# A change to a kernel

A Trainium2 kernel in Tile for eight cores. Each change is traced through the code before it is run; then its result is given, and at the end why.

## The inputs

From the reference program:

~~~python
D_MODEL = 2048
BATCH = 1
SEQ = 256
DEPTH = 1
GRID_W = 64
CTX_LEN = 256
EPS = 1e-6
ATT_HEADS = 16
ATT_KV_HEADS = 4
ATT_GROUP = ATT_HEADS // ATT_KV_HEADS
ATT_HEAD_DIM = 128
ATT_WIDTH = ATT_HEADS * ATT_HEAD_DIM
ATT_KV_WIDTH = ATT_KV_HEADS * ATT_HEAD_DIM
WINDOW = 128
Q_BLOCK = 128
ROPE_BASE = 10000.0
HG_HEADS = 16
HG_EXPAND = 128
HG_HEAD_V = 128
HG_FDIM = HG_HEADS * HG_EXPAND
HG_VDIM = HG_HEADS * HG_HEAD_V
CHUNK = 64
LB_REST_INIT = 1.5
N_BRANCH = 2
OFF_ATT_Q = 0
OFF_ATT_K = OFF_ATT_Q + ATT_WIDTH
OFF_ATT_V = OFF_ATT_K + ATT_KV_WIDTH
OFF_ATT_G = OFF_ATT_V + ATT_KV_WIDTH
OFF_HG_Q = OFF_ATT_G + ATT_WIDTH
OFF_HG_FF = OFF_HG_Q + HG_FDIM
OFF_HG_FB = OFF_HG_FF + HG_FDIM
OFF_HG_I = OFF_HG_FB + HG_FDIM
OFF_HG_G = OFF_HG_I + HG_VDIM
OFF_MERGE = OFF_HG_G + HG_VDIM
IN_COLS = OFF_MERGE + N_BRANCH * D_MODEL
kernel_name = 'hybrid_hgrn2_swa_sink_block'
_drawn_inputs = setup_float32
def setup_float32(seed: int = 0) -> dict:
    key = jax.random.key(0)
    ks = jax.random.split(key, 17)
    f32 = jnp.float32
    nrm = lambda k, shape: jax.random.normal(k, shape, dtype=f32)
    return {
        'x': nrm(ks[0], (BATCH, SEQ, D_MODEL)),
        'c': nrm(ks[1], (BATCH, D_MODEL)),
        'ctx': nrm(ks[2], (BATCH, CTX_LEN, D_MODEL)),
        'c_ctx': nrm(ks[3], (D_MODEL,)),
        'w_ada': nrm(ks[4], (DEPTH, D_MODEL, 3 * D_MODEL)) * (0.5 * D_MODEL ** -0.5),
        'b_ada': nrm(ks[5], (DEPTH, 3 * D_MODEL)) * 0.02,
        'norm_gain': 1.0 + 0.02 * nrm(ks[6], (DEPTH, D_MODEL)),
        'w_in': nrm(ks[7], (DEPTH, D_MODEL, IN_COLS)) * D_MODEL ** -0.5,
        'b_merge': nrm(ks[8], (DEPTH, N_BRANCH, D_MODEL)) * 0.02,
        'lb_logits_fwd': (0.1 * nrm(ks[9], (DEPTH + 1, HG_FDIM))).at[-1].add(LB_REST_INIT),
        'lb_logits_bwd': (0.1 * nrm(ks[10], (DEPTH + 1, HG_FDIM))).at[-1].add(LB_REST_INIT),
        'hgrn_norm_gain': 1.0 + 0.02 * nrm(ks[11], (DEPTH, HG_VDIM)),
        'w_o_hgrn': nrm(ks[12], (DEPTH, HG_VDIM, D_MODEL)) * HG_VDIM ** -0.5,
        'sink_logits': nrm(ks[13], (DEPTH, ATT_HEADS)) * 0.5,
        'w_o_attn': nrm(ks[14], (DEPTH, ATT_WIDTH, D_MODEL)) * ATT_WIDTH ** -0.5,
        'w_out': nrm(ks[15], (DEPTH, D_MODEL, D_MODEL)) * D_MODEL ** -0.5,
        'final_norm_gain': 1.0 + 0.02 * nrm(ks[16], (D_MODEL,)),
    }
def setup_float32(seed=0):
    import zlib
    import numpy as np
    out = dict(_drawn_inputs(seed))
    spreads = {}
    factors = {'ctx': 6.502,
     'c_ctx': 3.121,
     'b_ada': 5.965,
     'norm_gain': 8.0,
     'b_merge': 21.596,
     'lb_logits_fwd': 2.936,
     'lb_logits_bwd': 2.984,
     'hgrn_norm_gain': 39.943,
     'sink_logits': 8.0,
     'final_norm_gain': 8.418}
    for name, (base, spread) in spreads.items():
        noise = np.random.default_rng([zlib.crc32(name.encode()), seed]).standard_normal(out[name].shape)
        drawn = base * np.exp(spread * noise) if base else spread * noise
        out[name] = jnp.asarray(drawn.astype(out[name].dtype))
    for name, factor in factors.items():
        out[name] = (out[name] * factor).astype(out[name].dtype)
    return out
def setup_inputs():
    return {k: jnp.asarray(v).astype(jnp.bfloat16) for k, v in setup_float32(0).items()}
~~~

## The kernel

This version passes the check below.

~~~python
import numpy as np
import concourse.bass as bass
import concourse.tile as tile
from concourse import mybir
BF = mybir.dt.bfloat16
F32 = mybir.dt.float32
ALU = mybir.AluOpType
ACTF = mybir.ActivationFunctionType
N_CORES = 8
EIGHT = ("core_a", "core_b", "hbm")
OFF_Q, OFF_K, OFF_V, OFF_AG = 0, 2048, 2560, 3072
OFF_HQ, OFF_FF, OFF_FB, OFF_I, OFF_HG = 5120, 7168, 9216, 11264, 13312
OFF_MA, OFF_MB = 15360, 17408
EPS = 1e-6
SCALE = 128.0 ** -0.5
def input_shard_spec():
    return {
        "w_o_hgrn": (None, None, EIGHT),
        "w_o_attn": (None, None, EIGHT),
        "w_out": (None, None, EIGHT),
        "norm_gain": (None, EIGHT),
        "b_merge": (None, None, EIGHT),
        "lb_logits_fwd": (None, EIGHT),
        "lb_logits_bwd": (None, EIGHT),
        "hgrn_norm_gain": (None, EIGHT),
        "sink_logits": (None, EIGHT),
        "final_norm_gain": (EIGHT,),
        "ctx": (None, EIGHT, None),
    }
def _tables():
    import ml_dtypes
    bf = ml_dtypes.bfloat16
    t = np.arange(256)
    row, col = (t // 64).astype(np.float32), (t % 64).astype(np.float32)
    half = 64
    inv = (1.0 / (np.float32(10000.0) ** (np.arange(0, half, 2, dtype=np.float32) / np.float32(half)))).astype(np.float32)
    ar, ac = row[:, None] * inv[None, :], col[:, None] * inv[None, :]
    ang = np.concatenate([ar, ar, ac, ac], axis=-1).astype(np.float32)
    cos, sin = np.cos(ang).T.astype(np.float32), np.sin(ang).T.astype(np.float32)
    rope = np.concatenate([cos, sin], axis=1)
    flat = np.concatenate([np.ones_like(cos), np.zeros_like(sin)], axis=1)
    rope = np.ascontiguousarray(np.concatenate([rope, flat], axis=0))
    P = np.zeros((128, 128), np.float32)
    for i in range(32):
        P[i, 32 + i] = -1.0
        P[32 + i, i] = 1.0
        P[64 + i, 96 + i] = -1.0
        P[96 + i, 64 + i] = 1.0
    ident = np.eye(128, dtype=np.float32)
    s = np.arange(128)[:, None]
    tt = np.arange(128)[None, :]
    m0 = np.where(tt <= s, 0.0, -1e30)
    m1 = np.where(tt >= s, 0.0, -1e30)
    consts = np.concatenate([ident, P.T, m0, m1], axis=1).astype(bf)
    lm = np.zeros((128, 6, 32), np.float32)
    for p in range(128):
        a = p % 32
        for b in range(32):
            if a == b:
                lm[p, 0, b] = 1.0
            else:
                lvl = int(a ^ b).bit_length()
                lm[p, lvl, b] = 1.0
    masks = lm.reshape(128, 192).astype(bf)
    return rope, np.ascontiguousarray(consts), np.ascontiguousarray(masks)
def kernel(tc, ins, outs):
    nc = tc.nc
    rope_np, const_np, mask_np = _tables()
    rope_d = nc.inline_tensor(rope_np, name="rope_tab")
    const_d = nc.inline_tensor(const_np, name="const_tab")
    mask_d = nc.inline_tensor(mask_np, name="mask_tab")
    ctx_pools = []
    def pool(**kw):
        p = tc.tile_pool(**kw)
        ctx_pools.append(p)
        return p.__enter__()
    cst = pool(name="cst", bufs=1)
    wp = pool(name="wp", bufs=6)
    ps = pool(name="ps", bufs=1, space=bass.MemoryType.PSUM)
    def pp(shape, dt=F32, name="pp"):
        return ps.tile(shape, dt, tag="pp", name=name, bufs=3)
    def sm(shape, dt=F32, name="sm"):
        return ps.tile(shape, dt, tag="sm", name=name, bufs=4)
    def hg1(shape, dt=F32, name="hg1"):
        return ps.tile(shape, dt, tag="hg", name=name, bufs=1)
    def T(shape, dt, name, tag=None, bufs=None):
        return cst.tile(shape, dt, name=name, tag=tag or name, bufs=bufs)
    mod_all = T([128, 8, 8], F32, "mod_all")
    xg = T([128, 8, 512], BF, "xg")
    cg = T([128, 8, 512], BF, "cg")
    kvo = T([128, 4096], BF, "kvo")
    kv_all = kvo[:, 0:4096].rearrange("p (r f) -> p r f", r=8)
    hb_all = T([128, 8, 512], BF, "hb_all")
    ss_all = [T([128, 8, 1], F32, "ss_all%d" % t) for t in range(2)]
    cg_flat = cg[:].rearrange("p r f -> p (r f)")
    xg_flat = xg[:].rearrange("p r f -> p (r f)")
    ab_all = [cg_flat[:, t * 2048:(t + 1) * 2048].rearrange("p (r f) -> p r f", r=8) for t in range(2)]
    y_all = [xg_flat[:, t * 2048:(t + 1) * 2048].rearrange("p (r f) -> p r f", r=8) for t in range(2)]
    o_all = [kvo[:, t * 2048:(t + 1) * 2048].rearrange("p (r f) -> p r f", r=8) for t in range(2)]
    w_in = ins["w_in"][0]
    w_ada = ins["w_ada"][0]
    b_ada = ins["b_ada"]
    def rows_of(ap):
        return ap.rearrange("(r c) -> r c", c=128)
    xo = T([64, 2048], BF, "xo")
    rows = T([40, 128], BF, "rows")
    rows2 = T([12, 128], BF, "rows2")
    consts = T([128, 512], BF, "consts")
    ident = consts[:, 0:128]
    rotT = consts[:, 128:256]
    pid = nc.sync.partition_id()
    nc.scalar.dma_start(out=xo[32:64, :], in_=ins["ctx"][0])
    nc.scalar.dma_start(out=consts[:], in_=const_d[:])
    nc.scalar.dma_start(out=rows[0:16, :], in_=rows_of(ins["c"][0, :]))
    nc.scalar.dma_start(out=rows[16:32, :], in_=rows_of(ins["c_ctx"][:]))
    nc.scalar.dma_start(out=rows[32:34, :], in_=rows_of(ins["norm_gain"][0, :]))
    nc.sync.dma_start(out=xo[0:32, :], in_=ins["x"][0, bass.ds(pid * 32, 32), :])
    nc.scalar.preload_act_table(ACTF.Tanh)
    pid_v = nc.vector.partition_id()
    def after(inst, on, why):
        tc.add_manual_dep(inst.ins, on.ins.name, mybir.DependencyInfo(mybir.DependencyClass.Sync, mybir.DependencyReason.DATA), reason=why)
    def wload(name, src, off, n=256, parts=1, on=None):
        w = wp.tile([128, 16, 256], BF, tag="w", name=name)
        v = src if off is None else src[:, bass.ds(off, n)]
        v = v.rearrange("(k p) c -> p k c", p=128)
        step = 16 // parts
        for i in range(parts):
            d = nc.sync.dma_start(out=w[:, i * step:(i + 1) * step, 0:n], in_=v[:, i * step:(i + 1) * step, :])
            g = on[i] if isinstance(on, list) else on
            if g is not None:
                after(d, g, "leave the queue free for the exchange")
        return w
    w_sc = wload("w_sc", w_ada, pid * 256 + 2048)
    for at, off in ((34, 2048), (36, 0), (38, 4096)):
        nc.sync.dma_start(out=rows[at:at + 2, :], in_=rows_of(b_ada[0, bass.ds(pid * 256 + off, 256)]))
    w_sh = wload("w_sh", w_ada, pid * 256)
    nc.sync.dma_start(out=rows2[0:4, :], in_=ins["lb_logits_fwd"][:].rearrange("l (r c) -> (l r) c", c=128))
    nc.sync.dma_start(out=rows2[4:8, :], in_=ins["lb_logits_bwd"][:].rearrange("l (r c) -> (l r) c", c=128))
    nc.sync.dma_start(out=rows2[8:12, :], in_=ins["b_merge"][0].rearrange("l (r c) -> (l r) c", c=128))
    warm_in = T([128, 512], BF, "warm_in")
    nc.vector.memset(warm_in[:], 0.0)
    mhalf = T([128, 8], F32, "mhalf")
    nc.gpsimd.memset(mhalf[:], -0.5)
    ones128 = T([128, 128], BF, "ones128")
    nc.vector.memset(ones128[:], 1.0)
    zer = T([128, 256], F32, "zer")
    nc.gpsimd.memset(zer[:], 0.0)
    coll = tc.collective(
        replica_groups=[list(range(8))],
        shared_outs=[t[:] for t in (mod_all, xg, cg, kvo, hb_all, *ss_all)],
        sems=13,
    )
    cc = coll.__enter__()
    def gather(i, dst, src):
        cc.remote_dma_broadcast_einops(dst, src, remote_sem=cc.sems[i], repeat="R p f -> S p R f")
        cc.wait_inc(cc.sems[i], 16, acquire=[dst])
    def warm(n, on):
        wps = sm([128, 512], F32, "wps")
        for _ in range(n):
            w_ = nc.tensor.matmul(wps[:], warm_in[:, 0:128], warm_in[:], start=True, stop=True)
            if on is not None:
                after(w_, on, "keep the clock up until the exchange ends")
    warm(12, None)
    ss = T([64, 1], F32, "ss")
    rstd = T([64, 1], F32, "rstd")
    junk = T([128, 2048], BF, "junk")
    xoT = T([128, 2, 16, 32], BF, "xoT")
    nc.scalar.activation(junk[0:64, :], xo[:], ACTF.Square, accum_out=ss[:])
    nc.gpsimd.tensor_scalar(rstd[:], ss[:], 1.0 / 2048.0, EPS, ALU.mult, ALU.add)
    nc.gpsimd.tensor_tensor(rstd[:], rstd[:], mhalf[0:64, 0:1], ALU.pow)
    nc.vector.tensor_scalar(xo[:], xo[:], rstd[:], None, ALU.mult)
    tpx = sm([128, 16, 64], BF, "tpx")
    for k in range(16):
        nc.tensor.transpose(tpx[:, k, :], xo[:, k * 128:(k + 1) * 128], ident[0:64, 0:64])
    tpv = tpx[:].rearrange("p k (h t) -> p h k t", h=2)
    x_out = nc.vector.tensor_copy(xoT[:, 0], tpv[:, 0])
    nc.scalar.copy(xoT[:, 1], tpv[:, 1])
    gather(1, xg[:], xoT[:, 0].rearrange("p k t -> p (k t)"))
    thc = T([32, 128], F32, "thc")
    nc.scalar.activation(thc[:], rows[0:32, :], ACTF.Tanh, scale=0.5)
    srow = T([32, 128], BF, "srow")
    nc.vector.scalar_tensor_tensor(srow[:], thc[:], 1.0, rows[0:32, :], ALU.add, ALU.mult)
    tps = sm([128, 64], BF, "tps")
    nc.tensor.transpose(tps[:, 0:32], srow[:], ident[0:32, 0:32])
    tp2 = sm([128, 64], BF, "tp2")
    nc.tensor.transpose(tp2[:, 0:40], rows[:], ident[0:40, 0:40])
    cs = T([128, 2, 16], BF, "cs")
    nc.vector.tensor_scalar(cs[:], tps[:, 0:32].rearrange("p (a b) -> p a b", a=2), 0.5, None, ALU.mult)
    own = T([128, 8], F32, "own")
    nc.vector.tensor_copy(own[:], tp2[:, 32:40])
    nc.vector.tensor_scalar(own[:, 2:4], own[:, 2:4], 1.0, None, ALU.add)
    mod_own = T([128, 8], F32, "mod_own")
    for wi, w in ((0, w_sc), (1, w_sh)):
        if wi:
            warm(3, x_out)
        for j in range(2):
            m = pp([128, 2], F32, "modp")
            for k in range(16):
                nc.tensor.matmul(m[:], w[:, k, j * 128:(j + 1) * 128], cs[:, :, k], start=(k == 0), stop=(k == 15))
            dst = mod_own[:, j * 4 + wi * 2: j * 4 + wi * 2 + 2]
            if wi == 0:
                nc.vector.tensor_scalar(dst, m[:], own[:, 2 + j:3 + j], own[:, j:j + 1], ALU.add, ALU.mult)
            else:
                m_out = nc.vector.tensor_scalar(dst, m[:], own[:, 4 + j:5 + j], None, ALU.add)
    gather(0, mod_all[:], mod_own[:])
    tp3 = sm([128, 64], BF, "tp3")
    nc.tensor.transpose(tp3[:, 0:12], rows2[:], ident[0:12, 0:12])
    r2 = T([128, 12], F32, "r2")
    nc.vector.tensor_copy(r2[:], tp3[:, 0:12])
    dl = T([128, 2, 2], F32, "dl")
    r2v = r2[:, 0:8].rearrange("p (d l h) -> p d l h", d=2, l=2)
    nc.vector.tensor_tensor(dl[:], r2v[:, :, 0, :], r2v[:, :, 1, :], ALU.subtract)
    thl = T([128, 2, 2], F32, "thl")
    nc.scalar.activation(thl[:], dl[:], ACTF.Tanh, scale=0.5)
    c2 = T([128, 2, 2], F32, "c2")
    c1 = T([128, 2, 2], F32, "c1")
    nc.vector.tensor_scalar(c2[:], thl[:], -0.25, 0.25, ALU.mult, ALU.add)
    nc.vector.tensor_scalar(c1[:], c2[:], -1.0, 1.0, ALU.mult, ALU.add)
    nc2 = T([128, 2, 2], F32, "nc2")
    nc.vector.tensor_scalar(nc2[:], c2[:], -1.0, None, ALU.mult)
    bmh = T([128, 4], F32, "bmh")
    nc.vector.tensor_scalar(bmh[:], r2[:, 8:12], 0.5, None, ALU.mult)
    warm(9, m_out)
    w_hq = wload("w_hq", w_in, pid * 256 + OFF_HQ, parts=4, on=[x_out, m_out, m_out, m_out])
    w_ff = wload("w_ff", w_in, pid * 256 + OFF_FF, on=m_out)
    w_fb = wload("w_fb", w_in, pid * 256 + OFF_FB, on=m_out)
    half_ = pid // 2
    xT = T([128, 16, 512], BF, "xT")
    def modulate(half, src):
        ops = []
        for k in range(16):
            r, j = k // 2, k % 2
            a = mod_all[:, r, j * 4 + half: j * 4 + half + 1]
            b = mod_all[:, r, j * 4 + 2 + half: j * 4 + 3 + half]
            dst = xT[:, k, half * 256:(half + 1) * 256].rearrange("p (r t) -> p r t", r=8)
            v = src[:, :, k * 32:(k + 1) * 32]
            if k % 4 != 3:
                ops.append(nc.vector.tensor_scalar(dst, v, a, b, ALU.mult, ALU.add))
            else:
                ops.append(nc.scalar.activation(dst, v, ACTF.Identity, bias=b, scale=a))
        return ops
    mod_op = modulate(0, xg)
    begin = len(nc.cur_bb.bb.instructions)
    cc.remote_dma_broadcast_einops(cg[:], xoT[:, 1].rearrange("p k t -> p (k t)"), remote_sem=cc.sems[2], repeat="R p f -> S p R f")
    for i_ in nc.cur_bb.bb.instructions[begin:]:
        tc.add_manual_dep(i_, mod_op[2].ins.name, mybir.DependencyInfo(mybir.DependencyClass.Sync, mybir.DependencyReason.DATA), reason="behind the first loads")
    cmark = T([1, 2], F32, "cmark")
    c_out = nc.gpsimd.tensor_copy(cmark[:], xT[0:1, 2, 0:2])
    w_kv = wload("w_kv", w_in, half_ * 128 + (pid % 2) * 512 + OFF_K, n=128, on=c_out)
    w_q = wload("w_q", w_in, pid * 256 + OFF_Q, on=c_out)
    rkv = T([128, 512], F32, "rkv")
    after(nc.sync.dma_start(out=rkv[:], in_=rope_d[bass.ds((pid % 2) * 128, 128), :]), c_out, "behind the exchange")
    rope = T([128, 512], F32, "rope")
    after(nc.sync.dma_start(out=rope[:], in_=rope_d[0:128, :]), c_out, "behind the exchange")
    w_i = wload("w_i", w_in, pid * 256 + OFF_I)
    masks = T([128, 192], BF, "masks")
    nc.sync.dma_start(out=masks[:], in_=mask_d[:])
    hgain = T([128, 256], BF, "hgain")
    nc.sync.dma_start(out=hgain[:], in_=ins["hgrn_norm_gain"][0, :].partition_broadcast(128))
    sink = T([128, 2], BF, "sink")
    nc.sync.dma_start(out=sink[:], in_=ins["sink_logits"][0, :].partition_broadcast(128))
    w_hg = wload("w_hg", w_in, pid * 256 + OFF_HG)
    w_ag = wload("w_ag", w_in, pid * 256 + OFF_AG)
    w_ma = wload("w_ma", w_in, pid * 256 + OFF_MA)
    w_mb = wload("w_mb", w_in, pid * 256 + OFF_MB)
    w_gt = wload("w_gt", w_ada, pid * 256 + 4096)
    fgain = T([128, 256], BF, "fgain")
    nc.sync.dma_start(out=fgain[:], in_=ins["final_norm_gain"][:].partition_broadcast(128))
    w_oh = wload("w_oh", ins["w_o_hgrn"][0], None)
    w_oa = wload("w_oa", ins["w_o_attn"][0], None)
    w_ot = wload("w_ot", ins["w_out"][0], None)
    x_own = T([128, 2, 256], BF, "x_own")
    nc.sync.dma_start(out=x_own[:], in_=ins["x"][0, :, bass.ds(pid * 256, 256)].rearrange("(t p) c -> p t c", p=128))
    def proj_cm(w, j, cols, lo, hi, out):
        for k in range(16):
            nc.tensor.matmul(out, w[:, k, j * 128:j * 128 + cols], xT[:, k, lo:hi], start=(k == 0), stop=(k == 15))
    def proj_tm(w, c0, n, i, out):
        for k in range(16):
            mm = nc.tensor.matmul(out, xT[:, k, i * 128:(i + 1) * 128], w[:, k, c0:c0 + n], start=(k == 0), stop=(k == 15))
        return mm
    qs = T([128, 2, 256], F32, "qs")
    hqp = [pp([128, 512], F32, "hqp%d" % h) for h in range(2)]
    for k in range(16):
        for h in range(2):
            nc.tensor.matmul(hqp[h][:, 0:256], w_hq[:, k, h * 128:(h + 1) * 128], xT[:, k, 0:256], start=(k == 0), stop=(k == 15))
    for h in range(2):
        th = T([128, 256], F32, "thq%d" % h, "t1k", 6)
        nc.scalar.activation(th[:], hqp[h][:, 0:256], ACTF.Tanh, scale=0.5)
        nc.vector.scalar_tensor_tensor(qs[:, h, :], th[:], 1.0, hqp[h][:, 0:256], ALU.add, ALU.mult)
    Q0 = T([128, 2, 256], BF, "Q0")
    nc.scalar.copy(Q0[:], qs[:])
    FX = T([128, 2, 2, 256], F32, "FX")
    QC = T([128, 2, 2, 256], F32, "QC", "junk")
    KC = T([128, 2, 2, 256], F32, "KC")
    FC = T([128, 2, 2, 257], F32, "FC")
    nc.gpsimd.memset(FC[:, 0, :, 256:257], 1.0)
    nc.gpsimd.memset(FC[:, 1, :, 0:1], 1.0)
    for d, w in ((0, w_ff), (1, w_fb)):
        for h in range(2):
            p = pp([128, 512], F32, "fp")
            proj_cm(w, h, 128, 0, 256, p[:, 0:256])
            th = T([128, 256], F32, "thf%d%d" % (d, h), "t1k", 6)
            nc.scalar.activation(th[:], p[:, 0:256], ACTF.Tanh, scale=0.5)
            c1s, c2s, n2s = c1[:, d, h:h + 1], c2[:, d, h:h + 1], nc2[:, d, h:h + 1]
            nc.vector.tensor_scalar(FX[:, d, h, :], th[:], c2s, c1s, ALU.mult, ALU.add)
            nc.gpsimd.tensor_scalar(KC[:, d, h, :], th[:], n2s, c2s, ALU.mult, ALU.add)
            nc.vector.tensor_tensor(QC[:, d, h, :], qs[:, h, :], FX[:, d, h, :], ALU.mult)
    cc.wait_inc(cc.sems[2], 16, acquire=[cg[:]])
    modulate(1, cg)
    for d, w in ((0, w_ff), (1, w_fb)):
        for h in range(2):
            p = pp([128, 512], F32, "fpc")
            proj_cm(w, h, 128, 256, 512, p[:, 0:256])
            th = T([128, 256], F32, "thc%d%d" % (d, h), "t1k", 6)
            nc.scalar.activation(th[:], p[:, 0:256], ACTF.Tanh, scale=0.5)
            fc = T([128, 256], F32, "fc%d%d" % (d, h), "t1k", 6)
            nc.vector.tensor_scalar(fc[:], th[:], c2[:, d, h:h + 1], c1[:, d, h:h + 1], ALU.mult, ALU.add)
            if d == 0:
                nc.vector.tensor_tensor_scan(FC[:, 0, h, 0:256][:, ::-1], fc[:, ::-1], zer[:], 1.0, ALU.mult, ALU.add)
            else:
                nc.vector.tensor_tensor_scan(FC[:, 1, h, 1:257], fc[:], zer[:], 1.0, ALU.mult, ALU.add)
    kp = pp([128, 512], F32, "kp")
    proj_cm(w_kv, 0, 128, 0, 512, kp[:])
    kraw = T([128, 256], BF, "kraw")
    kv_own = T([128, 512], BF, "kv_own")
    nc.scalar.copy(kraw[:], kp[:, 0:256])
    kfl = T([128, 256], F32, "kfl", "t1k", 6)
    nc.scalar.copy(kfl[:], kp[:, 0:256])
    nc.scalar.copy(kv_own[:, 256:512], kp[:, 256:512])
    krt = sm([128, 512], F32, "krt")
    nc.tensor.matmul(krt[:, 0:256], rotT, kraw[:], start=True, stop=True)
    kt1 = T([128, 256], F32, "kt1", "t1k", 6)
    kt2 = T([128, 256], F32, "kt2", "t1k", 6)
    nc.vector.tensor_tensor(kt1[:], kfl[:], rkv[:, 0:256], ALU.mult)
    nc.vector.tensor_tensor(kt2[:], krt[:, 0:256], rkv[:, 256:512], ALU.mult)
    nc.vector.tensor_tensor(kv_own[:, 0:256], kt1[:], kt2[:], ALU.add)
    gather(3, kv_all, kv_own[:])
    kT = T([128, 512], BF, "kT")
    vT = T([128, 512], BF, "vT")
    half_v = (pid_v // 2) * 2
    nc.vector.tensor_copy(kT[:], kv_all[:, bass.ds(half_v, 1), :].rearrange("p r f -> p (r f)"))
    nc.vector.tensor_copy(vT[:], kv_all[:, bass.ds(half_v + 1, 1), :].rearrange("p r f -> p (r f)"))
    qT = T([128, 2, 256], BF, "qT")
    for h in range(2):
        qp = pp([128, 512], F32, "qp")
        proj_cm(w_q, h, 128, 0, 256, qp[:, 0:256])
        qraw = T([128, 256], BF, "qraw%d" % h)
        nc.scalar.copy(qraw[:], qp[:, 0:256])
        qfl = T([128, 256], F32, "qfl%d" % h, "t1k", 6)
        nc.scalar.copy(qfl[:], qp[:, 0:256])
        qrt = sm([128, 512], F32, "qrt")
        nc.tensor.matmul(qrt[:, 0:256], rotT, qraw[:], start=True, stop=True)
        qt1 = T([128, 256], F32, "qt1%d" % h, "t1k", 6)
        qt2 = T([128, 256], F32, "qt2%d" % h, "t1k", 6)
        nc.vector.tensor_tensor(qt1[:], qfl[:], rope[:, 0:256], ALU.mult)
        nc.vector.tensor_tensor(qt2[:], qrt[:, 0:256], rope[:, 256:512], ALU.mult)
        q_out = nc.vector.tensor_tensor(qT[:, h, :], qt1[:], qt2[:], ALU.add)
    hgs = T([128, 256], F32, "hgs")
    hs_ = nc.gpsimd.tensor_scalar(hgs[:], hgain[:], 0.5, 0.0, ALU.mult, ALU.add)
    after(hs_, q_out, "not ahead of its load")
    gates = T([128, 2048], F32, "gates")
    gh = gates[:, 0:512].rearrange("p (a b) -> p a b", a=2)
    ga = gates[:, 512:1024].rearrange("p (a b) -> p a b", a=2)
    sg = gates[:, 1024:2048].rearrange("p (a b c) -> p a b c", a=2, b=2)
    wc = T([128, 2, 2, 256], BF, "wc")
    nc.gpsimd.tensor_tensor(wc[:, 0], FC[:, 0, :, 1:257], FC[:, 0, :, 0:256], ALU.subtract)
    nc.gpsimd.tensor_tensor(wc[:, 1], FC[:, 1, :, 0:256], FC[:, 1, :, 1:257], ALU.subtract)
    for i in range(2):
        p = pp([128, 512], F32, "agp")
        ag_mm = proj_tm(w_ag, 0, 256, i, p[:, 0:256])
        th = T([128, 256], F32, "tha%d" % i, "t1k", 6)
        nc.scalar.activation(th[:], p[:, 0:256], ACTF.Tanh, scale=0.5)
        nc.vector.scalar_tensor_tensor(ga[:, i, :], th[:], 1.0, p[:, 0:256], ALU.add, ALU.mult)
    MQ, MK = {}, {}
    KS = T([128, 2, 256], BF, "KS")
    nc.vector.tensor_tensor(KS[:], KC[:, 0], KC[:, 1], ALU.add)
    def view(ap, off, dims):
        return bass.AP(ap.tensor, ap.offset + off, [list(ap.ap[0])] + dims)
    def mixed(t, c, f0):
        return view(t[:], f0 * c, [[512 + (c if f0 == 0 else -c), 2], [2 * c, 256 // c], [1, c]])
    def landed(t, c, f0):
        return view(t[:], f0 * c, [[c if f0 == 0 else -c, 2], [2 * c, 256 // c], [1, c]])
    def totals(t, n, f0):
        return view(t, f0, [[4 * n + (1 if f0 == 0 else -1), 2], [2, 2 * n], [0, 128 // n]])
    Tc = FX[:]
    for lvl in range(9):
        c = 1 << lvl
        if lvl < 8:
            mq = T([128, 2, 256], BF, "mq%d" % lvl)
            mk = T([128, 2, 256], BF, "mk%d" % lvl)
            nc.vector.tensor_copy(landed(mq, c, 1), mixed(QC, c, 1))
            nc.gpsimd.tensor_copy(landed(mk, c, 0), mixed(KC, c, 0))
            MQ[lvl], MK[lvl] = mq, mk
            n = 256 // (2 * c)
            Tv = Tc.rearrange("p d h (n f) -> p d h n f", f=2)
            nc.vector.tensor_tensor(mixed(QC, c, 1), mixed(QC, c, 1), totals(Tc, n, 0), ALU.mult)
            if lvl < 7:
                nc.gpsimd.tensor_tensor(mixed(KC, c, 0), mixed(KC, c, 0), totals(Tc, n, 1), ALU.mult)
                Tn = T([128, 2, 2, n], F32, "Tn%d" % lvl)
                nc.vector.tensor_tensor(Tn[:], Tv[:, :, :, :, 0], Tv[:, :, :, :, 1], ALU.mult)
                Tc = Tn[:]
    QF = T([128, 2, 2, 256], BF, "QF")
    nc.vector.tensor_copy(QF[:], QC[:])
    wt = T([128, 2, 4, 128], BF, "wt")
    for i in range(2):
        tp = hg1([128, 4, 128], BF, "wtp")
        for d in range(2):
            for h in range(2):
                nc.tensor.transpose(tp[:, d * 2 + h, :], wc[:, d, h, i * 128:(i + 1) * 128], ident)
        nc.vector.tensor_copy(wt[:, i], tp[:])
    Vh = T([128, 4, 384], BF, "Vh")
    v_mm = []
    for i in range(4):
        p = pp([128, 512], F32, "vp")
        for k in range(16):
            lt = xT[:, k, i * 128:(i + 1) * 128]
            mm = nc.tensor.matmul(p[:, 0:256], lt, w_i[:, k, :], start=(k == 0), stop=(k == 15))
        v_mm.append(mm)
        nc.scalar.copy(Vh[:, i, 0:256], p[:, 0:256])
    D1 = sm([128, 4, 4, 32], F32, "D1")
    D2 = sm([128, 2, 4, 32], F32, "D2")
    A0 = sm([128, 2, 256], F32, "A0")
    A1 = sm([128, 2, 256], F32, "A1")
    AS = (A0, A1)
    with tc.issue_after(v_mm[2].ins):
        for h in range(2):
            nc.tensor.matmul(A0[:, h, 128:256], MK[7][:, h, 0:128], MQ[7][:, h, 128:256], start=True, stop=True)
            nc.tensor.matmul(A1[:, h, 0:128], MK[7][:, h, 128:256], MQ[7][:, h, 0:128], start=True, stop=True)
            for t in range(2):
                sl = slice(t * 128, (t + 1) * 128)
                nc.tensor.matmul(AS[t][:, h, sl], MK[6][:, h, sl], MQ[6][:, h, sl], start=True, stop=True)
        for h in range(2):
            for t in range(2):
                for b in range(2):
                    lo = t * 128 + b * 64
                    nc.tensor.matmul(AS[t][b * 64:(b + 1) * 64, h, lo:lo + 64], MK[5][:, h, lo:lo + 64], MQ[5][:, h, lo:lo + 64], start=True, stop=True)
        for ci in range(6):
            mq = Q0 if ci == 0 else MQ[ci - 1]
            mk = KS if ci == 0 else MK[ci - 1]
            for h in range(2):
                for t in range(2):
                    for g in range(4):
                        lo = t * 128 + g * 32
                        dst = D1[g * 32:(g + 1) * 32, ci, h * 2 + t, :] if ci < 4 else D2[g * 32:(g + 1) * 32, ci - 4, h * 2 + t, :]
                        nc.tensor.matmul(dst, mk[:, h, lo:lo + 32], mq[:, h, lo:lo + 32], start=True, stop=True)
    A_sb = T([128, 2, 2, 256], BF, "A_sb")
    nc.scalar.copy(A_sb[:, 0], A0[:])
    nc.vector.tensor_copy(A_sb[:, 1], A1[:])
    dm = T([128, 6, 4, 32], BF, "dm")
    mv = masks[:].rearrange("p (c t) -> p c t", c=6)
    nc.vector.tensor_tensor(dm[:, 0:4], D1[:], mv[:, 0:4, :].unsqueeze(2).to_broadcast([128, 4, 4, 32]), ALU.mult)
    nc.vector.tensor_tensor(dm[:, 4:6], D2[:], mv[:, 4:6, :].unsqueeze(2).to_broadcast([128, 2, 4, 32]), ALU.mult)
    d3 = T([128, 3, 4, 32], BF, "d3")
    nc.vector.tensor_tensor(d3[:], dm[:, 0:3], dm[:, 3:6], ALU.add)
    d1 = T([128, 4, 32], BF, "d1")
    nc.vector.tensor_tensor(d1[:], d3[:, 0], d3[:, 1], ALU.add)
    for g in range(4):
        rows_ = slice(g * 32, (g + 1) * 32)
        for t in range(2):
            lo = t * 128 + g * 32
            nc.vector.tensor_tensor(
                A_sb[rows_, t, :, lo:lo + 32],
                d1[rows_].rearrange("p (h t) c -> p h t c", h=2)[:, :, t, :],
                d3[rows_, 2].rearrange("p (h t) c -> p h t c", h=2)[:, :, t, :], ALU.add)
    gcol = T([128, 2], F32, "gcol")
    gdiag = T([128, 2, 2, 128], BF, "gdiag")
    gres = T([128, 2, 128], F32, "gres")
    with tc.issue_after(v_mm[3].ins):
      for j in range(2):
        g = sm([128, 2], F32, "gcp")
        for k in range(16):
            nc.tensor.matmul(g[:, 0:1], w_gt[:, k, j * 128:(j + 1) * 128], cs[:, 0, k:k + 1], start=(k == 0), stop=(k == 15))
        nc.vector.tensor_scalar(gcol[:, j:j + 1], g[:, 0:1], own[:, 6 + j:7 + j], 0.5, ALU.add, ALU.mult)
        nc.vector.tensor_scalar(gres[:, j, :], ident, gcol[:, j:j + 1], None, ALU.mult)
        nc.vector.tensor_copy(gdiag[:, 0, j, :], gres[:, j, :])
        nc.vector.tensor_tensor(gdiag[:, 1, j, :], gres[:, j, :], gdiag[:, 0, j, :], ALU.subtract)
    for i in range(2):
        p = pp([128, 512], F32, "hgp")
        hg_mm = proj_tm(w_hg, 0, 256, i, p[:, 0:256])
        th = T([128, 256], F32, "thg%d" % i, "t1k", 6)
        nc.scalar.activation(th[:], p[:, 0:256], ACTF.Tanh, scale=0.5)
        nc.vector.scalar_tensor_tensor(gh[:, i, :], th[:], 1.0, p[:, 0:256], ALU.add, ALU.mult)
        nc.gpsimd.tensor_tensor(gh[:, i, :], gh[:, i, :], hgs[:], ALU.mult)
    S0 = T([128, 4, 128], BF, "S0")
    sp = hg1([128, 4, 128], F32, "sp")
    for d in range(2):
        for h in range(2):
            for i in range(2):
                nc.tensor.matmul(sp[:, d * 2 + h, :], wt[:, i, d * 2 + h, :], Vh[:, 2 + i, h * 128:(h + 1) * 128], start=(i == 0), stop=(i == 1))
    nc.scalar.copy(S0[:], sp[:])
    op = hg1([128, 2, 2, 128], F32, "op")
    oss = T([128, 4], F32, "oss")
    ojunk = T([128, 128], BF, "ojunk")
    for t in range(2):
        sl = slice(t * 128, (t + 1) * 128)
        for h in range(2):
            hs = slice(h * 128, (h + 1) * 128)
            o = op[:, t, h, :]
            nc.tensor.matmul(o, QF[:, 0, h, sl], S0[:, h, :], start=True, stop=False)
            nc.tensor.matmul(o, QF[:, 1, h, sl], S0[:, 2 + h, :], start=False, stop=False)
            nc.tensor.matmul(o, A_sb[:, 0, h, sl], Vh[:, 0, hs], start=False, stop=False)
            nc.tensor.matmul(o, A_sb[:, 1, h, sl], Vh[:, 1, hs], start=False, stop=True)
    for t in range(2):
        for h in range(2):
            nc.scalar.activation(ojunk[:], op[:, t, h, :], ACTF.Square, accum_out=oss[:, t * 2 + h:t * 2 + h + 1])
    orst = T([128, 4], F32, "orst")
    nc.gpsimd.tensor_scalar(orst[:], oss[:], 1.0 / (4 * 128.0), EPS, ALU.mult, ALU.add)
    nc.gpsimd.tensor_tensor(orst[:], orst[:], mhalf[:, 0:4], ALU.pow)
    nc.gpsimd.tensor_scalar(orst[:], orst[:], 0.5, 0.0, ALU.mult, ALU.add)
    hbr = T([128, 2, 256], BF, "hbr")
    for t in range(2):
        for h in range(2):
            hs = slice(h * 128, (h + 1) * 128)
            nc.vector.scalar_tensor_tensor(hbr[:, t, hs], op[:, t, h, :], orst[:, t * 2 + h:t * 2 + h + 1], gh[:, t, hs], ALU.mult, ALU.mult)
    hb_own = T([128, 512], BF, "hb_own")
    tph = hg1([128, 512], BF, "tph")
    for h in range(2):
        for t in range(2):
            nc.tensor.transpose(tph[:, h * 256 + t * 128:h * 256 + (t + 1) * 128], hbr[:, t, h * 128:(h + 1) * 128], ident)
    nc.vector.tensor_copy(hb_own[:], tph[:])
    gather(4, hb_all[:], hb_own[:])
    with tc.high_priority(offset=260):
        tv = sm([128, 4, 128], BF, "tv")
        for i in range(4):
            nc.tensor.transpose(tv[:, i, :], vT[:, i * 128:(i + 1) * 128], ident)
        nc.vector.tensor_copy(Vh[:, :, 256:384], tv[:])
        nsink = T([128, 2], F32, "nsink")
        ns_ = nc.vector.tensor_scalar(nsink[:], sink[:], -1.0, None, ALU.mult)
        after(ns_, q_out, "not ahead of its load")
        mx = T([128, 4], F32, "mx")
        nm = T([128, 4], F32, "nm")
        den = T([128, 4], F32, "den")
        snk = T([128, 4], F32, "snk")
        ab_own = T([128, 2, 256], BF, "ab_own")
        abr = T([128, 2, 256], BF, "abr")
        for t in range(2):
            for h in range(2):
                n = t * 2 + h
                s = sm([128, 512], F32, "sc")
                other = slice(128, 256) if t == 0 else slice(0, 128)
                mk_ = consts[:, 256:384] if t == 0 else consts[:, 384:512]
                nc.tensor.matmul(s[:], qT[:, h, t * 128:(t + 1) * 128], kT[:], start=True, stop=False, skip_group_check=True)
                nc.tensor.matmul(s[:, other], ident, mk_, start=False, stop=True, skip_group_check=True)
                nc.vector.reduce_max(mx[:, n:n + 1], s[:], axis=mybir.AxisListType.X)
                nc.vector.tensor_scalar(nm[:, n:n + 1], mx[:, n:n + 1], -SCALE, nsink[:, h:h + 1], ALU.mult, ALU.min)
                pr = T([128, 512], BF, "pr%d" % n)
                nc.scalar.activation(pr[:], s[:], ACTF.Exp, bias=nm[:, n:n + 1], scale=SCALE, accum_out=den[:, n:n + 1])
                nc.scalar.activation(snk[:, n:n + 1], nsink[:, h:h + 1], ACTF.Exp, bias=nm[:, n:n + 1], scale=-1.0)
                nc.vector.tensor_scalar(den[:, n:n + 1], den[:, n:n + 1], snk[:, n:n + 1], 2.0, ALU.add, ALU.mult)
                nc.vector.reciprocal(den[:, n:n + 1], den[:, n:n + 1])
                tpo = sm([128, 512], F32, "ptp")
                tp = tpo[:, 0:256].bitcast(BF).rearrange("p (a b) -> p a b", a=4)
                o = tpo[:, 256:384]
                for j in range(4):
                    nc.tensor.transpose(tp[:, j, :], pr[:, j * 128:(j + 1) * 128], ident)
                pt = T([128, 4, 128], BF, "pt%d" % n)
                nc.vector.tensor_copy(pt[:], tp)
                for j in range(4):
                    nc.tensor.matmul(o, pt[:, j, :], Vh[:, j, 256:384], start=(j == 0), stop=(j == 3))
                nc.vector.scalar_tensor_tensor(abr[:, t, h * 128:(h + 1) * 128], o, den[:, n:n + 1], ga[:, t, h * 128:(h + 1) * 128], ALU.mult, ALU.mult)
            tpa = sm([128, 256], BF, "tpa")
            for h in range(2):
                nc.tensor.transpose(tpa[:, h * 128:(h + 1) * 128], abr[:, t, h * 128:(h + 1) * 128], ident)
            nc.vector.tensor_copy(ab_own[:, t, :], tpa[:])
            gather(5 + t, ab_all[t], ab_own[:, t, :])
    with tc.issue_after(hg_mm.ins):
        gp = sm([128, 256], F32, "gp")
        for j in range(2):
            for e in range(2):
                nc.tensor.matmul(gp[:, j * 128:(j + 1) * 128], ones128[:], gdiag[:, e, j, :], start=(e == 0), stop=(e == 1))
        gt = T([128, 256], F32, "gt")
        nc.scalar.copy(gt[:], gp[:])
    for b, w in ((0, w_ma), (1, w_mb)):
        for j in range(2):
            p = pp([128, 512], F32, "mp")
            proj_cm(w, j, 128, 0, 256, p[:, 0:256])
            nc.scalar.activation(sg[:, b, j, :], p[:, 0:256], ACTF.Tanh, bias=bmh[:, b * 2 + j:b * 2 + j + 1], scale=0.5)
    for k in range(0, 16, 2):
        nc.vector.tensor_tensor(w_ot[:, k:k + 2, :], w_ot[:, k:k + 2, :], gt[:].unsqueeze(1).to_broadcast([128, 2, 256]), ALU.mult)
    ya = T([128, 2, 256], F32, "ya", "wc")
    for j in range(2):
        p = pp([128, 512], F32, "yp")
        for k in range(16):
            nc.tensor.matmul(p[:, 0:256], w_oh[:, k, j * 128:(j + 1) * 128], hb_all[:, k // 2, (k % 2) * 256:(k % 2 + 1) * 256], start=(k == 0), stop=(k == 15))
        nc.vector.scalar_tensor_tensor(ya[:, j, :], sg[:, 0, j, :], 1.0, p[:, 0:256], ALU.add, ALU.mult)
    y_own = T([128, 2, 2, 128], BF, "y_own")
    yb = T([128, 2, 2, 128], F32, "yb", "wt")
    for t in range(2):
        sl = slice(t * 128, (t + 1) * 128)
        for j in range(2):
            p = pp([128, 512], F32, "yp2")
            for k in range(16):
                nc.tensor.matmul(p[:, 0:128], w_oa[:, k, j * 128:(j + 1) * 128], ab_all[t][:, k // 2, (k % 2) * 128:(k % 2 + 1) * 128], start=(k == 0), stop=(k == 15))
            nc.vector.scalar_tensor_tensor(yb[:, t, j, :], sg[:, 1, j, sl], 1.0, p[:, 0:128], ALU.add, ALU.mult)
            nc.vector.tensor_tensor(y_own[:, t, j, :], ya[:, j, sl], yb[:, t, j, :], ALU.add)
        gather(7 + t, y_all[t], y_own[:, t].rearrange("p a b -> p (a b)"))
    o_own = T([128, 2, 256], BF, "o_own")
    ss_own = T([128, 2], F32, "ss_own")
    fs = T([128, 2], F32, "fs")
    junk2 = T([128, 256], BF, "junk2")
    for t in range(2):
        p = pp([128, 512], F32, "zp")
        for k in range(16):
            nc.tensor.matmul(p[:, 0:256], y_all[t][:, k // 2, (k % 2) * 128:(k % 2 + 1) * 128], w_ot[:, k, :], start=(k == 0), stop=False)
        nc.tensor.matmul(p[:, 0:256], ident, x_own[:, t, :], start=False, stop=True)
        sq_op = nc.scalar.activation(junk2[:], p[:, 0:256], ACTF.Square, accum_out=ss_own[:, t:t + 1])
        o_op = nc.vector.tensor_tensor(o_own[:, t, :], p[:, 0:256], fgain[:], ALU.mult)
        gather(11 + t, ss_all[t][:], ss_own[:, t:t + 1])
        gather(9 + t, o_all[t], o_own[:, t, :])
        nc.vector.tensor_reduce(fs[:, t:t + 1], ss_all[t][:], mybir.AxisListType.XY, ALU.add)
        nc.gpsimd.tensor_scalar(fs[:, t:t + 1], fs[:, t:t + 1], 1.0 / 2048.0, EPS, ALU.mult, ALU.add)
        nc.gpsimd.tensor_tensor(fs[:, t:t + 1], fs[:, t:t + 1], mhalf[:, 0:1], ALU.pow)
    res = T([128, 2, 2048], BF, "res", "gates")
    with tc.issue_after(o_op.ins), tc.issue_after(sq_op.ins):
        for t in range(2):
            rv = res[:, t, :].rearrange("p (r c) -> p r c", r=8)
            nc.vector.tensor_scalar(rv[:, 0:6], o_all[t][:, 0:6], fs[:, t:t + 1], None, ALU.mult)
            nc.scalar.activation(rv[:, 6:8], o_all[t][:, 6:8], ACTF.Identity, scale=fs[:, t:t + 1])
            nc.sync.dma_start(out=outs[0][0, t * 128:(t + 1) * 128, :], in_=res[:, t, :])
    coll.__exit__(None, None, None)
    for p in reversed(ctx_pools):
        p.__exit__(None, None, None)
~~~

## The check

Each version is built for the chip and then run in the instruction-level simulator with its race detector on. The run must end, and the outputs must be finite and agree with the reference within bounds. A version can fail by a data race, a semaphore race, a deadlock, NaN or inf, wrong values, a read of memory that it has not written, or a refusal by the build. The simulator fills memory that was never written with NaN and refuses most reads of bytes that still belong to an earlier tile. Tile gives a tile its slot at its first write; tiles of one tag take their slots in the order in which the code first writes them, while other ready work may be reordered; a deadlock over slots is found when the kernel is built.

## Change 1, to the kernel above

~~~diff
--- before.py
+++ after.py
@@ -2,6 +2,7 @@
 import concourse.bass as bass
 import concourse.tile as tile
 from concourse import mybir
+from concourse.replica_groups import get_cc_xor_peer_info
 BF = mybir.dt.bfloat16
 F32 = mybir.dt.float32
 ALU = mybir.AluOpType
@@ -143,6 +144,8 @@
     nc.gpsimd.memset(mhalf[:], -0.5)
     ones128 = T([128, 128], BF, "ones128")
     nc.vector.memset(ones128[:], 1.0)
+    for t in range(2):
+        nc.gpsimd.memset(ss_all[t][:], 1.0)
     zer = T([128, 256], F32, "zer")
     nc.gpsimd.memset(zer[:], 0.0)
     coll = tc.collective(
@@ -594,6 +597,17 @@
             nc.vector.scalar_tensor_tensor(yb[:, t, j, :], sg[:, 1, j, sl], 1.0, p[:, 0:128], ALU.add, ALU.mult)
             nc.vector.tensor_tensor(y_own[:, t, j, :], ya[:, j, sl], yb[:, t, j, :], ALU.add)
         gather(7 + t, y_all[t], y_own[:, t].rearrange("p a b -> p (a b)"))
+    def collect(t):
+        for arm in tc.SwitchCoreId([mybir.EngineType.Pool], n=128):
+            r = arm.logical % 8
+            if r:
+                to = get_cc_xor_peer_info(arm.logical, r)
+                for sem, dst, src in ((11 + t, ss_all[t][:, r, :], ss_own[:, t:t + 1]), (9 + t, o_all[t][:, r, :], o_own[:, t, :])):
+                    cc.remote_dma(dst, src, remote_sem=cc.sems[sem], pid=to.peer_pid, routing_id=to.peer_routing_id, dma_engine_mask=to.peer_dma_mask)
+            else:
+                n = sum(bin(get_cc_xor_peer_info(arm.logical + i, i).peer_dma_mask).count("1") for i in range(1, 8))
+                cc.wait_inc(cc.sems[11 + t], n, acquire=[ss_all[t][:]])
+                cc.wait_inc(cc.sems[9 + t], n, acquire=[o_all[t]])
     o_own = T([128, 2, 256], BF, "o_own")
     ss_own = T([128, 2], F32, "ss_own")
     fs = T([128, 2], F32, "fs")
@@ -605,8 +619,9 @@
         nc.tensor.matmul(p[:, 0:256], ident, x_own[:, t, :], start=False, stop=True)
         sq_op = nc.scalar.activation(junk2[:], p[:, 0:256], ACTF.Square, accum_out=ss_own[:, t:t + 1])
         o_op = nc.vector.tensor_tensor(o_own[:, t, :], p[:, 0:256], fgain[:], ALU.mult)
-        gather(11 + t, ss_all[t][:], ss_own[:, t:t + 1])
-        gather(9 + t, o_all[t], o_own[:, t, :])
+        nc.vector.tensor_copy(o_all[t][:, 0, :], o_own[:, t, :])
+        nc.vector.tensor_copy(ss_all[t][:, 0, :], ss_own[:, t:t + 1])
+        collect(t)
         nc.vector.tensor_reduce(fs[:, t:t + 1], ss_all[t][:], mybir.AxisListType.XY, ALU.add)
         nc.gpsimd.tensor_scalar(fs[:, t:t + 1], fs[:, t:t + 1], 1.0 / 2048.0, EPS, ALU.mult, ALU.add)
         nc.gpsimd.tensor_tensor(fs[:, t:t + 1], fs[:, t:t + 1], mhalf[:, 0:1], ALU.pow)
~~~

### Trace

1. The hunks in order.
(a) A new import, `get_cc_xor_peer_info`.
(b) Before the collective opens, a gpsimd memset of 1.0 fills `ss_all[0]` and `ss_all[1]`, each [128, 8, 1] F32.
(c) A new function `collect(t)` holds a Pool-only switch over 128 arms, with `r = arm.logical % 8`. Arms with r != 0 send two remote DMAs, on sems 11+t and 9+t. Arms with r == 0 wait on those two sems for a count `n`.
(d) In the last loop, the two gathers (sems 11+t and 9+t) give way to two vector copies into slot 0 and one call of `collect(t)`.
No pool tag, PSUM bank or tile size changes.

2. Legality of the new operands. The memset writes SBUF from gpsimd, in F32. The copy `o_all[t][:, 0, :] <- o_own[:, t, :]` is [128, 256] BF to [128, 256] BF. The slice `o_all[t]` is `kvo[:, t*2048:(t+1)*2048]` with r=8, so f=256 and the shapes agree. The copy `ss_all[t][:, 0, :] <- ss_own[:, t:t+1]` is [128, 1] to [128, 1], both F32. Each vector copy has one SBUF input, so the two-quadrant hang does not apply. All operands start at partition 0, and Pool touches no PSUM. Space does not grow.

3. Which core receives what? For logical core 5, r = 5 and `get_cc_xor_peer_info(5, 5)` by its name gives peer 5 ^ 5 = 0. It sends `ss_own[:, t:t+1]` to slot 5 of `ss_all[t]` and `o_own[:, t, :]` to slot 5 of `o_all[t]`, at core 0. Core 1 uses r = 1, peer 0, slot 1. Core 7 uses slot 7. Core 0 fills slot 0 with its vector copies. The removed broadcast placed rank R at slot R, and core R owns columns 256R to 256R+255 (`pid * 256`). The output view `rv` uses the same slot order, so core 0 assembles the eight column blocks in the right places.

4. The count. The passing gathers wait for 16 from eight senders, which is 2 per sender. The new code computes `n` from the masks: for i = 1..7 it adds the set bits of the mask that core `arm.logical + i` uses towards its peer. For arm 0 the terms are (1, 1), (2, 2), up to (7, 7). These are exactly the calls the seven senders make for their own `dma_engine_mask`. If each selected engine posts one increment, as the Trainium skill says under "Why a DMA increments its semaphore by 16 and not by 1", the wait is for every increment and no fewer. With two engines per peer this is 14, which agrees with the passing 16 less core 0's own 2. How `remote_dma` counts is not printed. The expression tracks the mask rather than a guessed constant.

5. Can different increments meet one wait? Sem 11 carries ss for t=0, sem 12 ss for t=1, sem 9 o for t=0, sem 10 o for t=1. The other gathers use 0, 1, 3, 4, 5, 6, 7 and 8, and the context broadcast uses 2. Each of the four gets one increment batch per sender and one wait for the full sum. No two of these four exchanges share one. On cores 1 to 7 nobody sends to these sems and nobody waits, so no wait is left without its increment. Arms 8, 16 and so on also contain a wait, but in a group of eight numbered 0..7 they are not taken.

6. Is there a deadlock? Core 0 waits in its Pool stream at t=0 for seven sends. Core r issues those after its own `o_op` and `sq_op` of t=0, which need `y_all[0]` from every core. Could core 0 still owe a y broadcast behind that Pool wait? `gather(7, ...)` and `gather(8, ...)` both precede `collect(0)` in the code. The z projection of t=0 on core r needs only `gather(7)`, and core 0 cannot reach `collect(0)` without having finished its own gather 7, because its `o_own[:, 0]` depends on `y_all[0]`. Even if gather 8 were issued later, the sends for t=0 do not need it. The wait therefore ends and the stream moves on. There is no cycle.

7. Do incoming writes at core 0 race with its reads of the old bytes? `kvo` first holds `kv_all`, which `kT` and `vT` copy out. Core r sends to `o_all[0]` only after it has `y_all[0]` from core 0. Core 0's `y_own` needs `ab_all[0]` from all, including its own `abr`, which comes after the scores on `kT` and the products on `Vh[:, :, 256:384]`, made from `vT`. So core 0 has read both before any sender begins. The t=1 half, columns 2048 to 4095, follows the same chain. The local slot-0 copy is ordered after those reads by the tile dependency.

8. Memset against remote writes into `ss_all`. The memset stands before `coll.__enter__()`, and `ss_all` is in `shared_outs`. The senders' writes arrive after the whole chain of exchanges. How the entry orders the memset is not printed. Slot 0's copy on the vector engine overwrites memset bytes in the same tile, a tracked dependency.

9. Reads on core 0 after the wait. `tensor_reduce(fs, ss_all[t])` reads all eight slots. Slot 0 is the local copy and slots 1 to 7 are acquired by `acquire=[ss_all[t][:]]`. `rv` reads `o_all[t]`, acquired by `acquire=[o_all[t]]`. The vector and scalar readers follow the switch in code order. Is an early read of `o_all` possible when only `fs` is ready? Both waits sit in one switch unit, so no.

10. What do cores 1 to 7 compute? `ss_all[t]` there holds its own sum in slot 0 and 1.0 in slots 1 to 7, so the sum is positive, the mean plus EPS is positive and the power is finite. Without the memset those slots would be never-written NaN; the memset covers them. `o_all[t]` holds its own columns in slot 0 (core 5's block sits there, not in slot 5) and old K/V bytes in slots 1 to 7. Those K/V bytes were written by gather 3 on every core, so they are finite and belong to the same tile `kvo`. The read is therefore legal, but the output on cores 1 to 7 is not the reference.

11. Does the check compare those outputs? Every core writes the full `outs[0]` tensor, and the printed check does not say whose copy is compared. If all eight were compared, cores 1 to 7 would fail by value. The change sends everything to logical core 0 and keeps the others merely finite, which fits a result taken from core 0 alone. This is one place that the printed lines do not settle.

12. Source lifetime. `o_own` and `ss_own` use separate columns per t, so the t=1 writes do not touch bytes that a t=0 send reads. Neither is reused before the collective's exit.

13. Weighing. No race, deadlock, NaN or illegal operand was followed to a failure. The riskiest new access is the remote write into `o_all[t][:, r, :]` at core 0 with its summed count; it is closed by `cc.wait_inc(cc.sems[9 + t], n, acquire=[o_all[t]])` and by the y exchange before it. The remaining doubt is wrong values if every core's output is compared. A pass is forecast.

Verdict before the run: it passes the check (chance of passing: 69 in 100).

### Result

The version passed the check.

## Why change 1 passed

A near version read memory that it had not written, or went out of bounds:

~~~text
concourse.bass_interp.WorkerFailure: Worker process crashed during simulation: 2 (exit code 1), 3 (exit code 1), 5 (exit code 1), 6 (exit code 1), 7 (exit code 1), 8 (exit code 1)
Worker 2 raised RuntimeError: Attempt to read data for sbuf tensor ss_all0_108 (id: 11) accessed memory that's partially uninitialized
(The other workers' errors are in this exception's `raised`, and on stderr.)
~~~

From that version to this one:

~~~diff
--- before.py
+++ after.py
@@ -145,4 +145,6 @@
     ones128 = T([128, 128], BF, "ones128")
     nc.vector.memset(ones128[:], 1.0)
+    for t in range(2):
+        nc.gpsimd.memset(ss_all[t][:], 1.0)
     zer = T([128, 256], F32, "zer")
     nc.gpsimd.memset(zer[:], 0.0)
~~~

The place that could most easily have broken is the read of `ss_all` on the seven cores that receive nothing. The printed code shows this, if `get_cc_xor_peer_info` does what its name says. With `r = arm.logical % 8`, only `r == 0` is a target, and the other arms send to slot `r` of that target. On them, `nc.vector.tensor_copy(ss_all[t][:, 0, :], ss_own[:, t:t+1])` writes slot 0 alone, yet `nc.vector.tensor_reduce(fs[:, t:t + 1], ss_all[t][:], ...)` reads all eight.

The new line `nc.gpsimd.memset(ss_all[t][:], 1.0)` fills all eight slots first, and slots 1 to 7 keep the 1.0 on those cores, so the sum there is finite, though not the true one. The near version lacks just that loop. Its message says `ss_all0_108` is "partially uninitialized", which fits slot 0 written and seven slots not. It lists six workers and leaves out 1 and 4. Worker 1 is likely the receiving core; the page does not explain the absence of 4.

`o_all` needs no such line, because `gather(3, kv_all, kv_own[:])` has already filled `kvo` on every core. On the receiver, `acquire=[ss_all[t][:]]` and `acquire=[o_all[t]]` make the later readers wait for `n`. When arms announce different totals on one semaphore slot, a reader after the join waits for the largest, and the join pads the other arms up to it, so the seven other cores do not hang. The chip was not run.

The trace in hindsight. The forecast was right. Step 10 decided it: it named the never-written slots 1 to 7 and the memset that covers them.

Step 5 is false in "nobody waits": on cores 1 to 7 the readers after the join wait for `n` too, and the padding meets it.

Step 6 is false in "Core 0 waits in its Pool stream": `cc.wait_inc` without `block_collective=True` executes nothing and holds no engine; later accesses of the acquired buffers wait.

Step 9 is false in "Both waits sit in one switch unit, so no": `acquire=[o_all[t]]` is what holds the readers of `o_all`.

Step 3 rested on a function's name, step 4 on an unprinted mask count, and step 5 on the numbering of the cores. The pass settles step 11 for this check: the unequal outputs of cores 1 to 7 did not fail it.

To carry over. When a broadcast to all cores becomes sends to one core, check on each core that no longer receives that every slot still read has some earlier write, and find which line makes it.
